# A change to a kernel

A Trainium2 kernel in Tile. Each change is traced through the code before it is run; then its result is given, and at the end why.

## The inputs

From the reference program:

~~~python
D_MODEL = 1024
BATCH = 1
SEQ = 2048
DEPTH = 1
N_META = 16
D_MIX = D_MODEL
D_CONV = D_MIX // 2
CONV_WIDTH = 31
GLA_HEADS = 4
GLA_DV = (D_MIX - D_CONV) // GLA_HEADS
GLA_DK = GLA_DV // 2
GLA_GATE_RANK = 16
GLA_TAU = 16.0
CHUNK = 64
D_FF = 4 * D_MODEL
LN_EPS = 1e-5
DEEPNORM_ALPHA = (2.0 * DEPTH) ** 0.25
DEEPNORM_BETA = (8.0 * DEPTH) ** -0.25
SPLIT_SIZES = (D_CONV, D_CONV,
               GLA_HEADS * GLA_DK, GLA_HEADS * GLA_DK,
               GLA_HEADS * GLA_DV, GLA_HEADS * GLA_DV,
               GLA_GATE_RANK)
D_IN = sum(SPLIT_SIZES)
SPLIT_IDX = tuple(int(i) for i in np.cumsum(SPLIT_SIZES)[:-1])
kernel_name = "hymba_conformer_gla_deepnorm"
_first_inputs = setup_inputs
_narrow_inputs = setup_inputs
~~~

The reference program's inputs, by name, type and shape:

~~~text
x: float32 [1, 2048, 1024]
meta_tokens: float32 [16, 1024]
ln_in_g: float32 [1024]
ln_in_b: float32 [1024]
w_in: float32 [1, 1024, 2576]
conv_w: float32 [1, 31, 512]
conv_b: float32 [1, 512]
conv_ln_g: float32 [1, 512]
conv_ln_b: float32 [1, 512]
gate_up: float32 [1, 16, 256]
gate_bias: float32 [1, 256]
gla_norm_g: float32 [1, 128]
w_out: float32 [1, 1024, 1024]
ln1_g: float32 [1, 1024]
ln1_b: float32 [1, 1024]
w_ff1: float32 [1, 1024, 4096]
w_ff2: float32 [1, 4096, 1024]
ln2_g: float32 [1, 1024]
ln2_b: float32 [1, 1024]
~~~

## The kernel

This version passes the check below. Parts that the changes do not touch are left out, as marked.

~~~python
from contextlib import ExitStack
import numpy as np
import concourse.bass as bass
import concourse.tile as tile
from concourse import mybir
from concourse.masks import make_identity
from concourse._compat import with_exitstack
F32 = mybir.dt.float32
F32R = mybir.dt.float32r
BF16 = mybir.dt.bfloat16
I32 = mybir.dt.int32
AF = mybir.ActivationFunctionType
ALU = mybir.AluOpType
P = 128
D = 1024
SEQ = 2048
NMETA = 16
SUB = 512
NSUB = SEQ // SUB
TT = SUB // P
KD = D // P
DCONV = 512
CT = DCONV // P
CW = 31
HALO = CW - 1
NH = 4
DV = 128
CH = 64
NCH = SUB // CH
RANK = 16
TAU = 16.0
DFF = 4096
G = 2
NG = DFF // (P * G)
GP = 4
NGR = NG // GP
ORDER = (1, 7, 5, 6, 2, 3, 4)
EPS = 1e-5
ALPHA = 2.0 ** 0.25
QSCALE = 64.0 ** -0.5
C_VAL, C_GATE, C_Q, C_K, C_V, C_R, C_GD = 0, 512, 1024, 1280, 1536, 2048, 2560
RING = 10
NBN = 2
CONV_LATE = 100
NFR = 10
SM_CW, SM_CB, SM_CG, SM_CLB, SM_GB, SM_GG = 0, 124, 128, 132, 136, 138
SM_N = 139
class Unit:
    __slots__ = ("fn", "loads", "cost")
    def __init__(self, fn, loads=(), cost=5.2):
        self.fn, self.loads, self.cost = fn, list(loads), cost
class Side:
    def __init__(self, gen, n, start, end):
        self.gen, self.n, self.start, self.end = gen, n, start, end
        self.done = 0
        self.over = False
    def step(self, k):
        for _ in range(k):
            if self.over:
                return
            try:
                next(self.gen)
                self.done += 1
            except StopIteration:
                self.over = True
    def finish(self):
        while not self.over:
            self.step(1)
class Program:
    def __init__(self, ring):
        self.ring = ring
        self.units = []
        self.loads = []
        self.slot = {}
        self.sides = []
        self.nxt = self.live = self.now = 0
        self.late = []
    def load(self, fn):
        self.loads.append(fn)
        return len(self.loads) - 1
    def defer(self, n, fn):
        self.late.append((self.now + n, fn))
    def add(self, fn, loads=(), cost=5.2):
        self.units.append(Unit(fn, loads, cost))
    def mark(self):
        return len(self.units)
    def side(self, gen, n, start, end):
        self.sides.append(Side(gen, n, start, end))
    def pre(self, n):
        for _ in range(n):
            self.slot[self.nxt] = self.loads[self.nxt]()
            self.nxt += 1
            self.live += 1
    def emit(self):
# ... lines 95 to 101 left out
        for i, u in enumerate(self.units):
            if i:
                self.pre(min(len(self.loads) - self.nxt, self.ring - self.live))
            for s in self.sides:
                if not s.over and i >= s.start:
                    if i >= s.end:
                        s.finish()
# ... lines 109 to 121 left out
def hymba_kernel(ctx: ExitStack, tc: tile.TileContext, x, meta, ln_in_g, ln_in_b, w_in, small, gate_up,
                 w_out, ln1_g, ln1_b, w1, w2, ln2_g, ln2_b, out):
    nc = tc.nc
    PSUM = bass.MemoryType.PSUM
    cpool = ctx.enter_context(tc.tile_pool(name="cpool", bufs=1))
    xtp = ctx.enter_context(tc.tile_pool(name="xtp", bufs=4))
    wp = ctx.enter_context(tc.tile_pool(name="wp", bufs=RING))
    rawp = ctx.enter_context(tc.tile_pool(name="rawp", bufs=4))
    cvs = ExitStack()
    cv = cvs.enter_context(tc.tile_pool(name="cv", bufs=1, side="right"))
    stp = ctx.enter_context(tc.tile_pool(name="stp", bufs=4))
    dp = ctx.enter_context(tc.tile_pool(name="dp", bufs=1, space=bass.MemoryType.DRAM))
    mmp = ctx.enter_context(tc.tile_pool(name="mmp", bufs=4, space=PSUM))
    tpp = ctx.enter_context(tc.tile_pool(name="tpp", bufs=2, space=PSUM))
    glp = ctx.enter_context(tc.tile_pool(name="glp", bufs=2, space=PSUM))
    ident = cpool.tile([P, P], F32, name="ident")
    make_identity(nc, ident)
    nhalf = cpool.tile([P, NH], F32, name="nhalf")
    nc.vector.memset(nhalf, -0.5)
    sm = cpool.tile([P, SM_N], F32, name="sm")
    s0d = [[dp.tile([P, D], F32, name=f"s0d{s}_{t}") for t in range(TT)] for s in range(NSUB)]
    hd = [[dp.tile([P, HALO + SUB], F32, name=f"hd{s}_{c}") for c in range(CT)] for s in range(NSUB)]
    s1d = [[dp.tile([P, D], F32, name=f"s1d{s}_{t}") for t in range(TT)] for s in range(NSUB)]
    hor = [[[dp.tile([P, GP, SUB], F32, name=f"hor{h}_{g}_{i}") for i in range(7)] for g in range(NGR)]
           for h in range(2)]
    td = {i: [[dp.tile([P, 2, 512], F32, name=f"td{i}_{q}_{u}") for u in range(2)] for q in range(NGR)] for i in (5, 6)}
    a1d = [[dp.tile([P, SUB], F32, name=f"a1d{h}_{g}") for g in range(NFR)] for h in range(2)]
    mixd = [[dp.tile([P, CT, SUB], F32, name=f"mixd{s}_{i}") for i in range(2)] for s in range(NSUB)]
    prog = Program(RING)
    def mm_tile():
        return mmp.tile([P, 512], F32, tag="mm", name="mm")
    def tp_tile():
        return tpp.tile([P, 512], F32, tag="tp", name="tp")
    def gl_tile():
        return glp.tile([P, 512], F32, tag="gl", name="gl")
    def split(hi, lo, src, eng=None):
        nc.scalar.copy(hi, src)
        (eng or nc.vector).tensor_tensor(out=lo, in0=src, in1=hi.bitcast(F32), op=ALU.subtract)
    def load_w(src, nk, eng=None):
        def fn():
            raw = rawp.tile([P, 512], F32, tag="raw", name="raw")
            if nk == 2:
                nc.sync.dma_start(out=raw.rearrange("p (k c) -> p k c", k=2),
                                  in_=src.rearrange("(k p) c -> p k c", p=P))
            else:
                nc.sync.dma_start(out=raw, in_=src)
            sl = wp.tile([P, 2, 512], F32R, tag="w", name="wsl")
            split(sl[:, 0, :], sl[:, 1, :], raw, eng)
            return sl
        return prog.load(fn)
    def loads_ch(w, c0):
        return [load_w(w[k2 * 256:(k2 + 1) * 256, c0:c0 + 256], 2) for k2 in range(KD // 2)]
    def loads_tok(w, c0):
        return [load_w(w[k * P:(k + 1) * P, c0:c0 + 512], 1) for k in range(KD)]
    def rstd_of(out_, var, n):
        p = out_.shape[0]
        nc.vector.tensor_scalar(out=out_, in0=var, scalar1=EPS, scalar2=None, op0=ALU.add)
        nc.gpsimd.tensor_tensor(out=out_, in0=out_, in1=nhalf[:p, :n], op=ALU.pow)
    def stats_bn(t, p=P):
        st = stp.tile([P, 2, 6], F32, tag="bn", name="bn")
        for c in range(2):
            nc.vector.bn_stats(st[:p, c], t[:p, c * 512:(c + 1) * 512])
        mv = stp.tile([P, 2], F32, tag="mv", name="mv")
        nc.vector.bn_aggr(mv[:p], st[:p])
        nm = stp.tile([P, 1], F32, tag="nm", name="nm")
        nc.vector.tensor_scalar(out=nm[:p], in0=mv[:p, 0:1], scalar1=-1.0, scalar2=None, op0=ALU.mult)
        rs = stp.tile([P, 1], F32, tag="rs", name="rs")
        rstd_of(rs[:p], mv[:p, 1:2], 1)
        return nm, rs
    def stats_act(t, sums, pool, tag):
        nm = stp.tile([P, 1], F32, tag="nm", name="nm")
        if sums is None:
            sums = stp.tile([P, 1], F32, tag="sm", name="sm1")
# ... lines 195 to 199 left out
        junk = pool.tile([P, D], BF16, tag=tag, name="junk", **({} if pool is rawp else {"bufs": 2}))
        sq = stp.tile([P, 1], F32, tag="sq", name="sq")
        nc.scalar.activation(junk, t, AF.Square, bias=nm, accum_out=sq)
        rs = stp.tile([P, 1], F32, tag="rs", name="rs")
        nc.vector.tensor_scalar(out=rs, in0=sq, scalar1=1.0 / D, scalar2=EPS, op0=ALU.mult, op1=ALU.add)
        nc.gpsimd.tensor_tensor(out=rs, in0=rs, in1=nhalf[:, :1], op=ALU.pow)
        return nm, rs
    def ln_apply(t, st, g, b, p=P):
        nm, rs = st
        for c in range(2):
            sl = t[:p, c * 512:(c + 1) * 512]
            nc.vector.scalar_tensor_tensor(out=sl, in0=sl, scalar=nm[:p], in1=g[:p, c * 512:(c + 1) * 512],
                                           op0=ALU.add, op1=ALU.mult)
            nc.vector.scalar_tensor_tensor(out=sl, in0=sl, scalar=rs[:p], in1=b[:p, c * 512:(c + 1) * 512],
                                           op0=ALU.mult, op1=ALU.add)
            yield
    def transpose_split(t, dst, tt):
        for half in range(2):
            ps = tp_tile()
            for j in range(4):
                k = half * 4 + j
                nc.tensor.transpose(ps[:, j * P:(j + 1) * P], t[:, k * P:(k + 1) * P], ident)
            pv = ps.rearrange("p (k t) -> p k t", k=4)
            split(dst[half][:, :, 0, tt * P:(tt + 1) * P], dst[half][:, :, 1, tt * P:(tt + 1) * P], pv)
            yield
    def xt_pair():
        return [xtp.tile([P, 4, 2, SUB], F32R, tag="xt", name="xt") for _ in range(2)]
    def xs(pair, k, hl):
        return pair[k // 4][:, k % 4, hl, :]
    class NS:
        pass
    A = NS()
    xt = {}
    mixes = ExitStack()
    pa = mixes.enter_context(tc.tile_pool(name="pa", bufs=1, reuse_waits="tile"))
    A.g = pa.tile([P, D], F32, name="lng")
    A.b = pa.tile([P, D], F32, name="lnb")
    xin = {}
    def load_x(s, tt):
        t = xin[s, tt] = pa.tile([P, D], F32, tag="xin", name="xin", bufs=2)
        nc.sync.dma_start(out=t, in_=x[s * SUB + tt * P:s * SUB + (tt + 1) * P, :])
    def prep_tile(s, tt):
        if s or tt == 0:
            load_x(s, tt)
        t = xin[s, tt]
        if s == 0 and tt == 0:
            nc.sync.dma_start(out=A.g, in_=ln_in_g.partition_broadcast(P))
            nc.sync.dma_start(out=A.b, in_=ln_in_b.partition_broadcast(P))
        yield
        st = stats_bn(t) if s == 0 and tt < NBN else stats_act(t, None, pa, "sg")
        if s == 0 and tt == 0:
            prog.pre(4)
            load_x(0, 1)
# ... lines 253 to 255 left out
        yield from transpose_split(t, xt[s], tt)
        if s == 0 and tt == 0:
            prog.pre(RING - 4)
            consts()
    def prep(s):
        xt[s] = xt_pair()
        for tt in range(TT):
            yield from prep_tile(s, tt)
    PREP_N = TT * 6
    msk = pa.tile([P, P], F32, name="msk")
    rst = pa.tile([P, NCH, CH], F32, name="rst")
    gup = pa.tile([P, 256], F32R, name="gup")
    i2 = pa.tile([2 * NMETA, P], F32, name="i2")
    qbd = [pa.tile([P, 2, SUB], F32, name=f"qbd{p}") for p in range(2)]
    at = [pa.tile([P, NH, P], F32, name=f"at{i}") for i in range(2)]
    S = [pa.tile([P, 2, 256], F32, name=f"S{i}") for i in range(2)]
    wgd = pa.tile([P, KD * 32 + 96], F32R, name="wgd")
    xtm = None
    def consts():
        nc.sync.dma_start(out=sm, in_=small)
        gur = pa.tile([P, 256], F32, tag="t2", name="gur")
# ... lines 277 to 280 left out
        graw = pa.tile([P, KD, RANK], F32, tag="kx", name="graw", bufs=2)
# ... lines 282 to 295 left out
    def prep_meta():
        t = pa.tile([P, D], F32, tag="xin", name="xm", bufs=2)
# ... lines 298 to 300 left out
        m = cv.tile([P, KD * 32 + 96], F32R, tag="cy", name="xtm")
        nc.vector.tensor_copy(m[:, KD * 32:], qbd[0][:, 0, :96])
        ps = tp_tile()
        for k in range(KD):
            nc.tensor.transpose(ps[:, k * NMETA:(k + 1) * NMETA], t[:NMETA, k * P:(k + 1) * P],
# ... lines 306 to 310 left out
    def meta_matmul(mov, n):
        ps = gl_tile()
        for k in range(KD):
            ms = mov(k)
            for i, mv in enumerate(ms):
                nc.tensor.matmul(ps[:, :n], xtm[:, k * 32:k * 32 + P], mv, start=(k == 0 and i == 0),
                                 stop=(k == KD - 1 and i == len(ms) - 1))
        um = pa.tile([2 * NMETA, 512], F32, tag="t2", name="um")
        nc.scalar.copy(um[:, :n], ps[:2 * NMETA, :n])
        return um
    def meta_channels(um, c0):
        ps = gl_tile()
        nc.tensor.matmul(ps[:, :NMETA], um[:, c0:c0 + P], i2[:, :NMETA], start=True, stop=True)
        return ps
    def ch_matmul(ps, ws, m, mov):
        for k in range(KD):
            wsl = prog.slot[ws[k // 2]]
            wh = wsl[:, 0, (k % 2) * 256 + m * P:(k % 2) * 256 + (m + 1) * P]
            wl = wsl[:, 1, (k % 2) * 256 + m * P:(k % 2) * 256 + (m + 1) * P]
            nc.tensor.matmul(ps, wh, mov(k, 0), start=(k == 0), stop=False)
            nc.tensor.matmul(ps, wh, mov(k, 1), start=False, stop=False)
            nc.tensor.matmul(ps, wl, mov(k, 0), start=False, stop=(k == KD - 1))
    def gate_copy(ps_gd, n):
        gd = pa.tile([P, SUB], F32R, tag="h", name="gd", bufs=2)
        nc.scalar.copy(gd[:32, :n], ps_gd[:32, :n])
        nc.vector.tensor_tensor(out=gd[32:64, :n], in0=ps_gd[:32, :n], in1=gd[:32, :n].bitcast(F32),
                                op=ALU.subtract)
        nc.scalar.copy(gd[64:96, :n], ps_gd[:32, :n])
        return gd
    def gate_chain(gd, n, nch, cl, meta_):
        res = []
        for p in range(2):
            zp = mm_tile()
            nc.tensor.matmul(zp[:, :n], gup[:96, p * P:(p + 1) * P], gd[:96, :n], start=True, stop=True)
            r = NS()
            if meta_:
                ta, tb, tc_ = [pa.tile([P, NMETA], F32, tag=f"m{i}", name=f"m{i}", bufs=2) for i in range(3)]
            else:
                ta, tb, tc_ = [pa.tile([P, SUB], F32, tag=f"e{i}", name=f"e{i}", bufs=2) for i in range(1, 4)]
            r.e1, r.e3, r.e2 = ta, tb, tc_
            ta, tb = ta[:, :n], tb[:, :n]
            nc.scalar.activation(ta, zp[:, :n], AF.Identity, bias=sm[:, SM_GB + p:SM_GB + p + 1])
# ... lines 353 to 356 left out
        with tc.issue_after(pre.ins):
            for r in res:
                for f, kw in ((AF.Exp, dict(scale=-1.0)), (AF.Ln, dict(bias=1.0))):
                    nc.scalar.activation(r.e3[:, :n], r.e3[:, :n], f, **kw)
        for r in res:
            nc.vector.scalar_tensor_tensor(out=r.e1, in0=r.e1, scalar=0.0, in1=r.e3, op0=ALU.min, op1=ALU.subtract)
            nc.vector.tensor_tensor_scan(out=r.e2, data0=rst.rearrange("p c t -> p (c t)")[:, :n], data1=r.e1,
                                         initial=0.0, op0=ALU.mult, op1=ALU.add)
            bv = r.e2.rearrange("p (c t) -> p c t", t=cl)
            nc.vector.tensor_tensor(out=r.e3.rearrange("p (c t) -> p c t", t=cl),
                                    in0=bv[:, :, cl - 1:cl].broadcast_to([P, nch, cl]), in1=bv, op=ALU.subtract)
            nc.scalar.activation(r.e3, r.e3, AF.Exp, scale=1.0 / TAU)
            if not meta_:
                nc.scalar.activation(r.e1, r.e2, AF.Exp, scale=1.0 / TAU)
                nc.scalar.activation(r.e2, r.e2, AF.Exp, scale=-1.0 / TAU)
                r.d = pa.tile([P, NCH], F32, tag="d", name="d", bufs=4)
                r.dt = pa.tile([P, NCH // 2], F32, tag="dt", name="dt", bufs=4)
                nc.vector.tensor_copy(r.d, r.e1.rearrange("p (c t) -> p c t", t=CH)[:, :, CH - 1])
                dv = r.d.rearrange("p (c two) -> p c two", two=2)
                nc.vector.tensor_tensor(out=r.dt, in0=dv[:, :, 0], in1=dv[:, :, 1], op=ALU.mult)
        return res
    W = {}
    def win_units(s):
        w = W[s] = NS()
        w.h = [None] * CT
        def gd_unit():
            ps = mm_tile()
            for k in range(KD):
                for hl in range(2):
                    nc.tensor.matmul(ps, wgd[:, k * 32:k * 32 + P], xs(xt[s], k, hl),
                                     start=(k == 0 and hl == 0), stop=(k == KD - 1 and hl == 1))
            gd = gate_copy(ps, SUB)
            def rest():
                w.e = gate_chain(gd, SUB, NCH, CH, False)
            prog.defer(1, rest)
            if s == 0:
                um = meta_matmul(lambda k: [wgd[:, k * 32:k * 32 + P]], P)
                def rest_m():
                    w.em = gate_chain(gate_copy(meta_channels(um, 0), NMETA), NMETA, 1, NMETA, True)
                prog.defer(1, rest_m)
        def tok_mm(ps, wsl, k, tt):
            xh = xs(xt[s], k, 0)[:, tt * P:(tt + 1) * P]
            xl = xs(xt[s], k, 1)[:, tt * P:(tt + 1) * P]
            nc.tensor.matmul(ps, xh, wsl[:, 0, :], start=(k == 0), stop=False)
            nc.tensor.matmul(ps, xh, wsl[:, 1, :], start=False, stop=False)
            nc.tensor.matmul(ps, xl, wsl[:, 0, :], start=False, stop=(k == KD - 1))
        def tok_units(c0, evac, spread=False):
            ls = loads_tok(w_in, c0)
            st = NS()
            def unit(k):
                if k == 0:
                    st.ps = [gl_tile() if spread and tt < 2 else mm_tile() for tt in range(TT)]
                for tt in range(TT):
                    tok_mm(st.ps[tt], prog.slot[ls[k]], k, tt)
                    if k == KD - 1:
                        evac(tt, st.ps[tt])
            for k in range(KD):
                prog.add(lambda k=k: unit(k), [ls[k]], 2.6)
        def first_units(c0, evac):
            nonlocal xtm
            ls = [load_w(w_in[k * P:(k + 1) * P, c0:c0 + 512], 1) for k in range(KD)]
            def unit(tt):
                for _ in prep_tile(0, tt):
                    pass
                if 0 < tt + 1 < TT - 1:
                    load_x(0, tt + 2)
                ps = mm_tile()
                for k in range(KD):
                    tok_mm(ps, prog.slot[ls[k]], k, tt)
                evac(tt, ps)
            def unit_meta():
                nonlocal xtm
                xtm = prep_meta()
                um = meta_matmul(lambda k: [prog.slot[ls[k]][:, hl, :] for hl in range(2)], 512)
                pv = gl_tile()
                nc.tensor.matmul(pv, i2, um, start=True, stop=True)
                w.vm = pa.tile([P, 512], F32, tag="og", name="vm")
                nc.scalar.copy(w.vm, pv)
# ... lines 435 to 439 left out
        def v_evac(tt, ps):
            w.v[tt] = pa.tile([P, 512], F32, tag="v", name="v", bufs=4)
            nc.scalar.copy(w.v[tt], ps)
        def r_evac(tt, ps):
            sg = pa.tile([P, 512], F32, tag="sg", name="sg", bufs=2)
            nc.scalar.activation(sg, ps, AF.Sigmoid)
            w.r[tt] = pa.tile([P, 512], F32, tag="r", name="r", bufs=4)
            nc.vector.tensor_tensor(out=w.r[tt], in0=ps, in1=sg, op=ALU.mult)
        def ch_units(c0, evac, evac_m=None):
            ls = loads_ch(w_in, c0)
            def unit(m):
                if evac_m is not None and m == 1:
                    um = meta_matmul(lambda k: [prog.slot[ls[k // 2]][:, hl, (k % 2) * 256:(k % 2 + 1) * 256]
                                                for hl in range(2)], 256)
                ps = mm_tile()
                ch_matmul(ps, ls, m, lambda k, hl: xs(xt[s], k, hl))
                evac(m, ps)
                if evac_m is not None and m == 1:
                    def rest():
                        for q in range(2):
                            evac_m(q, meta_channels(um, q * P))
                    prog.defer(1, rest)
            return [(lambda m=m: unit(m), ls, 5.2) for m in range(2)]
        w.kx = [None, None]
        w.kdt = [None, None]
        def q_evac(p, ps):
            e = w.e[p]
            nc.vector.scalar_tensor_tensor(out=e.e1, in0=ps, scalar=QSCALE, in1=e.e1, op0=ALU.mult, op1=ALU.mult)
            for h in range(2):
                nc.scalar.copy(qbd[p][h * 64:(h + 1) * 64, h, :], e.e1[h * 64:(h + 1) * 64, :])
            qo = e.e1.rearrange("p (c two t) -> p c two t", two=2, t=CH)[:, :, 1, :]
            de = e.d.rearrange("p (c two) -> p c two", two=2)[:, :, 0:1]
            nc.vector.tensor_tensor(out=qo, in0=qo, in1=de.broadcast_to([P, NCH // 2, CH]), op=ALU.mult)
        def k_evac(p, ps):
            e = w.e[p]
            nc.vector.tensor_tensor(out=e.e2, in0=ps, in1=e.e2, op=ALU.mult)
            nc.vector.tensor_tensor(out=e.e3, in0=ps, in1=e.e3, op=ALU.mult)
            kx = w.kx[p] = pa.tile([P, SUB], F32, tag="kx", name="kx", bufs=2)
            pat = "p (c two t) -> p c two t"
            kxv = kx.rearrange(pat, two=2, t=CH)
            kdv = e.e3.rearrange(pat, two=2, t=CH)
            nc.scalar.copy(kxv[:, :, 0, :], kdv[:, :, 0, :])
            nc.scalar.copy(kxv[:, :, 1, :], e.e2.rearrange(pat, two=2, t=CH)[:, :, 1, :])
            do = e.d.rearrange("p (c two) -> p c two", two=2)[:, :, 1:2]
            nc.vector.tensor_tensor(out=kdv[:, :, 0, :], in0=kdv[:, :, 0, :],
                                    in1=do.broadcast_to([P, NCH // 2, CH]), op=ALU.mult)
            def rest():
                tp = tp_tile()
                for c in range(TT):
                    nc.tensor.transpose(tp[:, c * P:(c + 1) * P], e.e3[:, c * P:(c + 1) * P], ident)
                w.kdt[p] = pa.tile([P, TT, P], F32, tag="kdt", name="kdt", bufs=2)
                nc.scalar.copy(w.kdt[p].rearrange("p c d -> p (c d)"), tp)
            prog.defer(0, rest)
        def km_evac(p, ps):
            e = w.em[p]
            kd = pa.tile([P, P], F32, tag="sg", name="kdm", bufs=2)
            nc.vector.memset(kd, 0.0)
            nc.vector.tensor_tensor(out=kd[:, :NMETA], in0=ps[:, :NMETA], in1=e.e3[:, :NMETA], op=ALU.mult)
            tp = tp_tile()
            nc.tensor.transpose(tp[:, :P], kd, ident)
            kt = pa.tile([P, P], F32, tag="h", name="ktm", bufs=2)
            nc.scalar.copy(kt, tp[:, :P])
            sp = gl_tile()
            nc.tensor.matmul(sp[:, :256], kt, w.vm[:, p * 256:(p + 1) * 256], start=True, stop=True)
            for h in range(2):
                nc.vector.tensor_copy(S[0][h * 64:(h + 1) * 64, p, h * P:(h + 1) * P],
                                      sp[h * 64:(h + 1) * 64, h * P:(h + 1) * P])
        sig = {}
        def gate_evac(i, m, ps):
            ct = i * 2 + m
            sig[ct] = pa.tile([P, SUB], F32, tag="sg", name="sig", bufs=2)
            nc.scalar.activation(sig[ct], ps, AF.Sigmoid)
        def val_evac(i, m, ps):
            ct = i * 2 + m
            h = pa.tile([P, SUB], F32, tag="h", name="h", bufs=2)
            nc.vector.tensor_tensor(out=h, in0=ps, in1=sig[ct], op=ALU.mult)
            nc.sync.dma_start(out=hd[s][ct][:, HALO:], in_=h)
            if s:
                hdone.add((s, ct))
            if s + 1 < NSUB:
                nc.sync.dma_start(out=hd[s + 1][ct][:, :HALO], in_=h[:, SUB - HALO:])
        sigm = {}
        def gatem_evac(i, m, ps):
            ct = i * 2 + m
            sigm[ct] = pa.tile([P, NMETA], F32, tag="sgm", name="sgm", bufs=2)
            nc.scalar.activation(sigm[ct], ps[:, :NMETA], AF.Sigmoid)
        def valm_evac(i, m, ps):
            ct = i * 2 + m
            h = pa.tile([P, HALO], F32, tag="hm", name="hm", bufs=2)
            nc.vector.memset(h[:, :HALO - NMETA], 0.0)
            nc.vector.tensor_tensor(out=h[:, HALO - NMETA:], in0=ps[:, :NMETA], in1=sigm[ct], op=ALU.mult)
            nc.sync.dma_start(out=hd[0][ct][:, :HALO], in_=h)
            hdone.add((0, ct))
        def gate_val():
            for i in range(2):
                mk = lambda f, i=i: (lambda m, ps: f(i, m, ps))
                gu = ch_units(C_GATE + i * 256, mk(gate_evac), mk(gatem_evac) if s == 0 else None)
                vu = ch_units(C_VAL + i * 256, mk(val_evac), mk(valm_evac) if s == 0 else None)
                for m in range(2):
                    prog.add(*gu[m])
                    prog.add(*vu[m])
            w.gv_end = prog.mark()
        if s == 0:
            first_units(C_V, v_evac)
            gate_val()
        else:
            gate_val()
            tok_units(C_V, v_evac)
        w.gd = prog.mark()
        prog.add(gd_unit, cost=4.5)
        tok_units(C_R, r_evac, True)
        if s == NSUB - 1:
            prog.add(lambda: mix_load(0), cost=0.01)
        for u in ch_units(C_K, k_evac, km_evac if s == 0 else None):
            prog.add(*u)
        for u in ch_units(C_Q, q_evac):
            prog.add(*u)
    def gla(s):
        w = W[s]
        for c in range(TT):
            a = gl_tile().rearrange("p (h c) -> p h c", h=NH)
            lo, hi = c * P, c * P + CH
            for p in range(2):
                nc.tensor.matmul(a[:, 2 * p:2 * p + 2, :CH], w.e[p].e2[:, lo:lo + P], qbd[p][:, :, lo:hi],
                                 start=True, stop=True)
                nc.tensor.matmul(a[:, 2 * p:2 * p + 2, CH:], w.kx[p][:, lo:lo + P], qbd[p][:, :, hi:hi + CH],
                                 start=True, stop=True)
            yield
            ats = at[c % 2]
            nc.vector.copy_predicated(ats, msk.bitcast(I32).rearrange("p (a c) -> p a c", a=1)
                                      .broadcast_to([P, NH, P]), a)
            yield
            sin, sout = S[c % 2], S[(c + 1) % 2]
            ds_ = gl_tile().rearrange("p (a e) -> p a e", a=2)
            for p in range(2):
                nc.tensor.matmul(ds_[:, p, :], w.kdt[p][:, c, :], w.v[c][:, p * 256:(p + 1) * 256],
                                 start=True, stop=True)
            o = gl_tile()
            for p in range(2):
                nc.tensor.matmul(o[:, p * 256:(p + 1) * 256], w.e[p].e1[:, lo:lo + P], sin[:, p, :],
                                 start=(p == 0), stop=False)
            for h in range(NH):
                nc.tensor.matmul(o[:, h * P:(h + 1) * P], ats[:, h, :], w.v[c][:, h * P:(h + 1) * P],
                                 start=False, stop=(h == NH - 1))
            yield
            for p in range(2):
                for h in range(2):
                    rows, cols = slice(h * 64, (h + 1) * 64), slice(h * P, (h + 1) * P)
                    nc.vector.scalar_tensor_tensor(out=sout[rows, p, cols], in0=sin[rows, p, cols],
                                                   scalar=w.e[p].dt[rows, c:c + 1], in1=ds_[rows, p, cols],
                                                   op0=ALU.mult, op1=ALU.add)
            yield
            og = pa.tile([P, 512], F32, tag="og", name="og")
            ss = stp.tile([P, NH], F32, tag="ss", name="ss")
            for h in range(NH):
                nc.scalar.activation(og[:, h * P:(h + 1) * P], o[:, h * P:(h + 1) * P], AF.Square, scale=float(DV) ** -0.5,
                                     accum_out=ss[:, h:h + 1])
            rr = stp.tile([P, NH], F32, tag="rr", name="rr")
            rstd_of(rr, ss, NH)
            yield
            while w.r[c] is None:
                yield
            for h in range(NH):
                sl = slice(h * P, (h + 1) * P)
                nc.vector.scalar_tensor_tensor(out=og[:, sl], in0=o[:, sl], scalar=rr[:, h:h + 1],
                                               in1=w.r[c][:, sl], op0=ALU.mult, op1=ALU.mult)
            yield
            tp = tp_tile()
            for h in range(NH):
                nc.tensor.transpose(tp[:, h * P:(h + 1) * P], og[:, h * P:(h + 1) * P], ident)
            go = pa.tile([P, 512], F32, tag="go", name="go", bufs=1)
            nc.scalar.activation(go, tp, AF.Identity, scale=sm[:, SM_GG:SM_GG + 1])
            nc.sync.dma_start(out=mixd[s][1][:, :, lo:lo + P], in_=go.rearrange("p (h t) -> p h t", h=NH))
            yield
    GLA_N = TT * 7
    hdone = set()
    def conv(s):
        accs = []
        for ct in range(CT):
            while (s, ct) not in hdone:
                yield
            h = cv.tile([P, HALO + SUB], F32, tag="hin", name="hin", bufs=2)
            nc.sync.dma_start(out=h, in_=hd[s][ct])
            acc = cv.tile([P, SUB], F32, tag="cacc", name="cacc", bufs=4)
            wc = lambda j: sm[:, SM_CW + ct * CW + j:SM_CW + ct * CW + j + 1]
            nc.scalar.activation(acc, h[:, 0:SUB], AF.Identity, bias=sm[:, SM_CB + ct:SM_CB + ct + 1], scale=wc(0))
            yield
            for j in range(1, CW):
                nc.vector.scalar_tensor_tensor(out=acc, in0=h[:, j:j + SUB], scalar=wc(j), in1=acc,
                                               op0=ALU.mult, op1=ALU.add)
                yield
            accs.append(acc)
        for tt in range(TT):
            tp = tp_tile()
            for ct in range(CT):
                nc.tensor.transpose(tp[:, ct * P:(ct + 1) * P], accs[ct][:, tt * P:(tt + 1) * P], ident)
            st = stp.tile([P, 1, 6], F32, tag="cbn", name="cbn")
            nc.vector.bn_stats(st[:, 0], tp)
            mv = stp.tile([P, 2], F32, tag="mv", name="mv")
            nc.vector.bn_aggr(mv, st)
            rs = stp.tile([P, 1], F32, tag="rs", name="rs")
            rstd_of(rs, mv[:, 1:2], 1)
            nm = stp.tile([P, 1], F32, tag="nm", name="nm")
            nc.vector.scalar_tensor_tensor(out=nm, in0=mv[:, 0:1], scalar=-1.0, in1=rs, op0=ALU.mult, op1=ALU.mult)
            yield
            n = cv.tile([P, 512], F32, tag="cn", name="cn", bufs=2)
            nc.scalar.activation(n, tp, AF.Identity, bias=nm[:, 0:1], scale=rs[:, 0:1])
            tb = tp_tile()
            for ct in range(CT):
                nc.tensor.transpose(tb[:, ct * P:(ct + 1) * P], n[:, ct * P:(ct + 1) * P], ident)
            yield
            y = cv.tile([P, 512], F32, tag="cy", name="cy", bufs=1)
            for ct in range(CT):
                nc.scalar.activation(y[:, ct * P:(ct + 1) * P], tb[:, ct * P:(ct + 1) * P], AF.Identity,
                                     bias=sm[:, SM_CLB + ct:SM_CLB + ct + 1], scale=sm[:, SM_CG + ct:SM_CG + ct + 1])
            sg = cv.tile([P, 512], F32, tag="cn", name="csg", bufs=2)
            nc.scalar.activation(sg, y, AF.Sigmoid)
            nc.vector.tensor_tensor(out=y, in0=y, in1=sg, op=ALU.mult)
            nc.sync.dma_start(out=mixd[s][0][:, :, tt * P:(tt + 1) * P], in_=y.rearrange("p (c t) -> p c t", c=CT))
            yield
    CONV_N = CT * CW + TT * 3
    def later(gen, offset):
        while True:
            with tc.high_priority(offset=-offset):
                try:
                    next(gen)
                except StopIteration:
                    return
            yield
    B = NS()
    def open_b():
        for sd in prog.sides:
            if sd.end <= m_wout:
                sd.finish()
        mixes.close()
        B.pool = ctx.enter_context(tc.tile_pool(name="pb", bufs=1, reuse_waits="tile"))
        for nm_, src in (("g1", ln1_g), ("b1", ln1_b)):
            t = B.pool.tile([P, D], F32, name=nm_)
            nc.sync.dma_start(out=t, in_=src.partition_broadcast(P))
            setattr(B, nm_, t)
    def load_ln2():
        B.pool = ctx.enter_context(tc.tile_pool(name="pb2", bufs=1, side="right", reuse_waits="tile"))
        for nm_, src in (("g2", ln2_g), ("b2", ln2_b)):
            t = B.pool.tile([P, D], F32, name=nm_)
            nc.sync.dma_start(out=t, in_=src.partition_broadcast(P))
            setattr(B, nm_, t)
    def phase_pool(name, side):
        st = ExitStack()
        return st, st.enter_context(tc.tile_pool(name=name, bufs=1, side=side, reuse_waits="tile"))
    def open_w():
        B.ws, B.w = phase_pool("pw", "right")
    def open_f1():
        B.fs, B.f1 = phase_pool("pf1", "left")
    def close_w():
        B.ws.close()
    def open_h():
        B.ws.close()
        B.hs, B.h = phase_pool("ph", "right")
    def open_x():
        B.hs.close()
        B.xs, B.x = phase_pool("px", "right")
    def open_f2():
        B.fs.close()
        B.as_, B.acc = phase_pool("pacc", "left")
    def close_x():
        B.xs.close()
    def close_f2():
        B.as_.close()
    st1 = {}
    mx = {}
    def mix_load(s):
        mx[s] = xt_pair()
        for k in range(KD):
            raw = rawp.tile([P, 512], F32, tag="raw", name="mraw")
            nc.sync.dma_start(out=raw, in_=mixd[s][k // CT][:, k % CT, :])
            split(xs(mx[s], k, 0), xs(mx[s], k, 1), raw)
    wacc = {}
    def acc_load(s):
        for tt in range(TT):
            a = wacc[s, tt] = B.w.tile([P, D], F32, tag="wacc", name="wacc", bufs=4)
            nc.sync.dma_start(out=a, in_=s0d[s][tt])
    def wout_units(s, late=None):
        sums = {}
        def post(tt):
            a = wacc[s, tt]
            for _ in ln_apply(a, stats_act(a, sums[tt], rawp, "raw"), B.g1, B.b1):
                pass
            nc.sync.dma_start(out=s1d[s][tt], in_=a)
            if tt == 0:
                st1[s] = xt_pair()
            for _ in transpose_split(a, st1[s], tt):
                pass
        prog.add(lambda: acc_load(s), cost=0.01)
        for c in range(2):
            ls = loads_tok(w_out, c * 512)
            st = NS()
            def unit(k, c=c, ls=ls, st=st):
                if k == 0:
                    st.ps = [gl_tile() if tt < 2 else mm_tile() for tt in range(TT)]
                wsl = prog.slot[ls[k]]
                for tt in range(TT):
                    xh = xs(mx[s], k, 0)[:, tt * P:(tt + 1) * P]
                    xl = xs(mx[s], k, 1)[:, tt * P:(tt + 1) * P]
                    nc.tensor.matmul(st.ps[tt], xh, wsl[:, 0, :], start=(k == 0), stop=False)
                    nc.tensor.matmul(st.ps[tt], xh, wsl[:, 1, :], start=False, stop=False)
                    nc.tensor.matmul(st.ps[tt], xl, wsl[:, 0, :], start=False, stop=(k == KD - 1))
                    if k == KD - 1:
                        a = wacc[s, tt][:, c * 512:(c + 1) * 512]
                        if c == 0:
                            sums[tt] = stp.tile([P, 2], F32, tag="sums", name="sums", bufs=12)
                        nc.vector.scalar_tensor_tensor(out=a, in0=a, scalar=ALPHA, in1=st.ps[tt],
                                                       op0=ALU.mult, op1=ALU.add, accum_out=sums[tt][:, c:c + 1])
                if k == KD - 1 and c == 1:
                    for tt in range(TT):
                        if late is not None:
# ... lines 755 to 759 left out
    def back_units(half, stats, X):
        a, b = 2 * half, 2 * half + 1
        ps = {}
        def norm(tt):
            t = wacc[b, tt]
            yield from ln_apply(t, stats[tt], B.g1, B.b1)
            nc.sync.dma_start(out=s1d[b][tt], in_=t)
        def turn(tt):
            t = wacc[b, tt]
            ps[tt] = []
            for h in range(2):
                p_ = (tp_tile if tt % 2 else gl_tile)()
                for j in range(4):
                    k = h * 4 + j
                    nc.tensor.transpose(p_[:, j * P:(j + 1) * P], t[:, k * P:(k + 1) * P], ident)
                ps[tt].append(p_.rearrange("p (k t) -> p k t", k=4))
        def forms(tt):
            cols = slice(tt * P, (tt + 1) * P)
            p1, p2 = ps[tt]
            hl = lambda i: [X[i][:, :, j, cols] for j in range(2)]
            rd = lambda i: [x.bitcast(F32) for x in hl(i)]
            sub = lambda o, x, y: nc.vector.tensor_tensor(out=o, in0=x, in1=y, op=ALU.subtract)
            add = lambda o, x, y: nc.vector.tensor_tensor(out=o, in0=x, in1=y, op=ALU.add)
            split(*hl(3), p2)
            t1 = rawp.tile([P, 4, P], F32, tag="raw", name="t1")
# ... lines 785 to 788 left out
            t3 = rawp.tile([P, 4, P], F32, tag="raw", name="t3")
# ... lines 790 to 801 left out
        for i in (3, 5, 7):
            X[i] = B.f1.tile([P, 4, 2, SUB], F32R, name=f"x{i}")
        for i in (6, 4):
            X[i] = xtp.tile([P, 4, 2, SUB], F32R, tag="xt", name=f"x{i}")
# ... lines 806 to 814 left out
    BACK_N = TT * 6
    def ff1s_units(half, stats, f2):
        X, a1, h11 = {}, {}, {}
        def op_slot(src):
            sl = wp.tile([P, 4, 2, P], F32R, tag="w", name="wop")
            split(sl[:, :, 0, :], sl[:, :, 1, :], src)
            return sl
        def front_load(g, i):
            def fn():
                raw = rawp.tile([P, 4, P], F32, tag="raw", name="raw")
                nc.sync.dma_start(out=raw, in_=w1[(i - 1) * 512:i * 512, g * G * P:g * G * P + P]
                                  .rearrange("(k p) c -> p k c", p=P))
                return op_slot(raw)
            return prog.load(fn)
        def main_loads(g):
            r = {}
            def raw_fn(j):
                def fn():
                    t = r[j] = wp.tile([P, 4, 2 * P], F32, tag="w", name="w1r")
                    nc.sync.dma_start(out=t, in_=w1[j * 512:(j + 1) * 512, g * G * P:(g + 1) * G * P]
                                      .rearrange("(k p) c -> p k c", p=P))
                    return t
                return fn
            def op_fn(i):
                def fn():
# ... lines 840 to 842 left out
                    if i == 6:
                        r.s3 = rawp.tile([P, 4, P], F32, tag="raw", name="s3")
# ... lines 845 to 860 left out
        def order(g):
            return (6, 5, 7, 3, 4) if g < NFR else (1, 6, 2, 5, 7, 3, 4)
        def product(ps, sl, i, start):
            for k in range(4):
                wh, wl = sl[:, k, 0, :], sl[:, k, 1, :]
                nc.tensor.matmul(ps, wh, X[i][:, k, 0, :], start=start and k == 0, stop=False, skip_group_check=not start)
                nc.tensor.matmul(ps, wh, X[i][:, k, 1, :], start=False, stop=False, skip_group_check=not start)
                nc.tensor.matmul(ps, wl, X[i][:, k, 0, :], start=False, stop=(k == 3), skip_group_check=not start)
        def put(g, i, t, late=False):
            o = hor[half][g // GP][i - 1][:, g % GP, :]
            if late:
                prog.defer(1, lambda: nc.sync.dma_start(out=o, in_=t))
            else:
                nc.scalar.dma_start(out=o, in_=t)
        def square(t, src):
            nc.scalar.activation(t, src, AF.Relu)
            nc.scalar.activation(t, t, AF.Square)
        bank = {}
        front = [True]
        def reload(g):
            a1[g] = B.f1.tile([P, SUB], F32, tag="a1", name="a1", bufs=5)
            nc.sync.dma_start(out=a1[g], in_=a1d[half][g])
            h11[g] = B.f1.tile([P, SUB], F32, tag="h11", name="h11", bufs=3)
            nc.sync.dma_start(out=h11[g], in_=hor[half][g // GP][0][:, g % GP, :])
        def main_start():
            front[0] = False
            open_h()
            reload(0)
        def unit(g, i, l):
            if i in (1, 6, 5):
                bank[{1: "a", 6: "b", 5: "c"}[i]] = gl_tile() if i == 6 else mm_tile()
            ps = bank[{1: "a", 2: "a", 6: "b", 7: "b", 4: "b", 5: "c", 3: "c"}[i]]
            product(ps, prog.slot[l], i, i in (1, 6, 5))
            tt_ = lambda o, x, y, op=ALU.add: nc.vector.tensor_tensor(out=o, in0=x, in1=y, op=op)
            st = bank
            if g + 1 < NFR and not front[0] and i == 6:
                reload(g + 1)
            if i == 1:
                a1[g] = B.f1.tile([P, SUB], F32, tag="a1", name="a1", bufs=5)
# ... lines 900 to 902 left out
            elif i == 2:
                h11[g] = B.f1.tile([P, SUB], F32, tag="h11", name="h11", bufs=3)
                square(h11[g], ps)
                put(g, 1, h11[g])
            elif i == 6:
                st["u2"] = B.h.tile([P, SUB], F32, tag="h2", name="u2", bufs=8)
                tt_(st["u2"], a1[g], ps)
            elif i == 5:
                st["p5"] = B.h.tile([P, SUB], F32, tag="h2", name="p5", bufs=8)
# ... lines 912 to 917 left out
            elif i == 3:
# ... lines 919 to 921 left out
                s3 = B.h.tile([P, SUB], F32, tag="h2", name="s3", bufs=8)
                tt_(s3, h11[g], a21, ALU.subtract)
                put(g, 7, s3, True)
                tt_(a21, a21, st["p5"])
                put(g, 5, a21, True)
                tt_(h11[g], a21, h11[g], ALU.subtract)
                put(g, 6, h11[g], True)
            else:
                tt_(a1[g], a1[g], ps)
                square(a1[g], a1[g])
                put(g, 2, a1[g])
                s4 = B.h.tile([P, SUB], F32, tag="h2", name="s4", bufs=8)
                tt_(s4, a1[g], h11[g], ALU.subtract)
                put(g, 3, s4, True)
        def back():
            yield from back_units(half, stats, X)
# ... lines 938 to 943 left out
        def init():
            X[1], X[2] = st1[2 * half]
        prog.units[s0].fn = (lambda f: lambda: (init(), f()))(prog.units[s0].fn)
        for g in range(NG):
            ls = main_loads(g)
            for i in order(g):
                if i == 4 and g == NG - 1:
                    ff2_units(half, f2)
                    f2.head()
# ... lines 953 to 955 left out
    def op_tile(n):
        if n % 5 == 4:
            return B.x.tile([P, GP, 2, SUB], F32R, tag="ox", name="ox")
        return xtp.tile([P, GP, 2, SUB], F32R, tag="xt", name="op")
    def ff2_units(half, f2):
        seq = [(i, q) for i in ORDER for q in range(NGR)]
        lt, rt, accs, slots, stage, bank, res = {}, {}, {}, {}, {}, {}, {}
        count = [0]
        def nxt():
            count[0] += 1
            return op_tile(count[0] - 1)
        def raw_left(n):
            if n < len(seq):
                i, q = seq[n]
                if n == 0:
                    stage[n] = [B.f1.tile([P, 1, SUB], F32, tag="a1", name="lr", bufs=5) for _ in range(GP)]
                else:
                    stage[n] = [B.acc.tile([P, 2, SUB], F32, tag="lr", name="lr", bufs=4) for _ in range(GP // 2)]
                w = GP // len(stage[n])
                for u, t in enumerate(stage[n]):
                    nc.sync.dma_start(out=t, in_=hor[half][q][i - 1][:, u * w:(u + 1) * w])
        def load_left(n):
            if n < len(seq):
                i, q = seq[n]
                lt[n] = nxt()
                w = GP // len(stage[n])
                for u, r in enumerate(stage[n]):
                    o = lt[n][:, u * w:(u + 1) * w]
                    split(o[:, :, 0, :], o[:, :, 1, :], r)
        def raw_right(q, nm_, u):
            def fn():
                t = wp.tile([P, 2, 512], F32, tag="w", name="wr")
                if nm_[0] == "t":
                    nc.sync.dma_start(out=t, in_=td[int(nm_[1])][q][u])
                else:
                    r0 = (q * GP + 2 * u) * G * P
                    j, k = int(nm_[0]) - 1, int(nm_[1]) - 1
                    blk = w2[r0:r0 + 2 * G * P, k * 512:(k + 1) * 512]
                    nc.sync.dma_start(out=t, in_=blk.rearrange("(a j p) c -> j p a c", a=2, j=2)[j])
                return t
            return prog.load(fn)
# ... lines 997 to 1000 left out
        def right(n):
            i, q = seq[n]
            rt[n] = nxt()
            for u in range(2):
                ops = [prog.slot[l] for l in slots[n][u]]
                x = ops[0]
                if len(ops) == 2:
                    nc.vector.tensor_tensor(out=x, in0=x, in1=ops[1], op=ALU.subtract)
                split(rt[n][:, 2 * u:2 * u + 2, 0, :], rt[n][:, 2 * u:2 * u + 2, 1, :], x)
                if half == 0 and i in td:
                    nc.scalar.dma_start(out=td[i][q][u], in_=x)
        def add_right(n):
            if n < len(seq):
                i, q = seq[n]
                slots[n] = [[raw_right(q, nm_, u) for nm_ in parts[i]] for u in range(2)]
                prog.add(lambda: right(n), slots[n][0] + slots[n][1], 0.01)
        def start():
            for tt in range(TT):
                accs[tt] = a = NS()
                a.c = B.acc.tile([P, 4, 512], F32, tag="c", name="ac", bufs=4)
                a.slot = {1: a.c[:, 0], 6: a.c[:, 1], 7: a.c[:, 2], 5: a.c[:, 3]}
                a.a = a.c.rearrange("p k c -> p (k c)")[:, :D]
                a.b = a.c.rearrange("p k c -> p (k c)")[:, D:]
            fin[half] = accs
        def acc1(o, a, b, sc, to):
            nc.vector.scalar_tensor_tensor(out=o, in0=a, scalar=sc, in1=b, op0=ALU.mult, op1=ALU.add, accum_out=to)
        def res_load(tt):
            res[tt] = []
            for j in range(4):
                r = rawp.tile([P, 512], F32, tag="raw", name="res")
                nc.sync.dma_start(out=r, in_=s1d[2 * half + j // 2][tt][:, (j % 2) * 512:(j % 2 + 1) * 512])
                res[tt].append(r)
        def res_add(tt):
            x = accs[tt]
            x.sa = stp.tile([P, 2], F32, tag="sums", name="sums", bufs=12)
            x.sb = stp.tile([P, 2], F32, tag="sums", name="sums", bufs=12)
            for j in range(4):
                acc1(x.c[:, j], res[tt][j], x.c[:, j], ALPHA, x.sb[:, 1:2] if j == 3 else None)
        n_res = ORDER.index(2) * NGR
        def unit(n, tt):
            i, q = seq[n]
            if tt == 0 and n == 0:
                start()
            if q == 0:
                bank[tt] = mm_tile()
            ps = bank[tt]
            cols = slice(tt * P, (tt + 1) * P)
            for p in range(GP):
                lh, ll = lt[n][:, p, 0, cols], lt[n][:, p, 1, cols]
                ends = dict(stop=(q == NGR - 1 and p == GP - 1))
                nc.tensor.matmul(ps, lh, rt[n][:, p, 0, :], start=(q == 0 and p == 0), stop=False)
                nc.tensor.matmul(ps, lh, rt[n][:, p, 1, :], start=False, stop=False)
                nc.tensor.matmul(ps, ll, rt[n][:, p, 0, :], start=False, **ends)
            if tt == 1 and 0 <= n - n_res < TT:
                res_add(n - n_res)
            if tt == 2 and 0 <= n + 1 - n_res < TT:
                res_load(n + 1 - n_res)
            if half and i == 4 and q < 2 and tt >= 2:
                for _ in ln2(2, 2 * q + tt - 2):
                    pass
# ... lines 1061 to 1071 left out
            else:
                o, to = {2: (x.c[:, 0], x.sa[:, 0:1]), 3: (x.c[:, 1], x.sa[:, 1:2]), 4: (x.c[:, 2], x.sb[:, 0:1])}[i]
                acc1(o, o, ps, 1.0, to)
                if half and i == 4:
                    for _ in ln2(3, tt):
                        pass
        def head():
            prog.add(lambda: raw_left(0), cost=0.01)
            prog.add(lambda: load_left(0), cost=0.01)
            add_right(0)
        def body():
            z = lambda f, *a: prog.add(lambda: f(*a), cost=0.01)
            for n in range(len(seq)):
# ... lines 1085 to 1091 left out
                add_right(n + 1)
                if n == len(seq) - 1 and half == 0:
                    z(mix_load, 2)
                if half and n == len(seq) - 2:
                    for m, tt in ((0, 0), (0, 1), (1, 0), (1, 1), (0, 2), (0, 3), (1, 2), (1, 3)):
                        prog.add(lambda n=n + m, tt=tt: unit(n, tt), cost=2.7)
                    break
                for tt in range(TT):
                    prog.add(lambda n=n, tt=tt: unit(n, tt), cost=2.7)
                    if tt == 1:
                        z(load_left, n + 2 if n else 1)
                    if n == 0 and tt == 3:
                        z(load_left, 2)
                        z(raw_left, 3)
        f2.head, f2.body = head, body
    def ff_units(half, stats=None):
        f2 = NS()
        ff1s_units(half, stats, f2)
        mark = prog.mark()
        f2.body()
        return mark
    fin = {}
    def ln2(s, tt):
        x = fin[s // 2][tt]
        a, sm_ = (x.b, x.sb) if s % 2 else (x.a, x.sa)
        st = stats_act(a, sm_, rawp, "raw")
        yield
        yield from ln_apply(a, st, B.g2, B.b2)
        rows = out[s * SUB + tt * P:s * SUB + (tt + 1) * P, :]
        if s == NSUB - 1:
            for c in range(2):
                nc.sync.dma_start(out=rows[:, c * 512:(c + 1) * 512], in_=a[:, c * 512:(c + 1) * 512])
        else:
            nc.sync.dma_start(out=rows, in_=a)
    def ln2_sub(s):
        for tt in range(TT):
            yield from ln2(s, tt)
# ... lines 1129 to 1171 left out
def kernel(**inputs):
# ... lines 1173 to 1186 left out
    ]
    nc = _bacc.Bacc("TRN2", target_bir_lowering=False, num_devices=1, dynamic_dma_scratch_size=1024)
    arrays, args = {}, []
    for name, a in ins:
        a = np.ascontiguousarray(a)
        arrays[f"in_{name}_dram"] = a
        args.append(nc.dram_tensor(f"in_{name}_dram", a.shape, mybir.dt.from_np(a.dtype), kind="ExternalInput").ap())
    args.append(nc.dram_tensor("out_0_dram", (SEQ, D), F32, kind="ExternalOutput").ap())
# ... lines 1195 to 1199 left out
~~~

## The check

Each version is built for the chip and then run in the instruction-level simulator with its race detector on. The run must end, and the outputs must be finite and agree with the reference within bounds. A version can fail by a data race, a semaphore race, a deadlock, NaN or inf, wrong values, a read of memory that it has not written, or a refusal by the build. The simulator fills memory that was never written with NaN and refuses most reads of bytes that still belong to an earlier tile. Tile gives a tile its slot at its first write; tiles of one tag take their slots in the order in which the code first writes them, while other ready work may be reordered; a deadlock over slots is found when the kernel is built.

## Change 1, to the kernel above

~~~diff
--- before.py
+++ after.py
@@ -572,12 +572,16 @@
             sin, sout = S[c % 2], S[(c + 1) % 2]
             ds_ = gl_tile().rearrange("p (a e) -> p a e", a=2)
             for p in range(2):
-                nc.tensor.matmul(ds_[:, p, :], w.kdt[p][:, c, :], w.v[c][:, p * 256:(p + 1) * 256],
-                                 start=True, stop=True)
+                for h in range(2):
+                    rows, cols = slice(h * 64, (h + 1) * 64), slice(h * P, (h + 1) * P)
+                    nc.tensor.matmul(ds_[rows, p, cols], w.kdt[p][:, c, rows], w.v[c][:, (2 * p + h) * P:(2 * p + h + 1) * P],
+                                     start=True, stop=True)
             o = gl_tile()
             for p in range(2):
-                nc.tensor.matmul(o[:, p * 256:(p + 1) * 256], w.e[p].e1[:, lo:lo + P], sin[:, p, :],
-                                 start=(p == 0), stop=False)
+                for h in range(2):
+                    rows, cols = slice(h * 64, (h + 1) * 64), slice(h * P, (h + 1) * P)
+                    nc.tensor.matmul(o[:, (2 * p + h) * P:(2 * p + h + 1) * P], w.e[p].e1[rows, lo:lo + P], sin[rows, p, cols],
+                                     start=(p == 0 and h == 0), stop=False)
             for h in range(NH):
                 nc.tensor.matmul(o[:, h * P:(h + 1) * P], ats[:, h, :], w.v[c][:, h * P:(h + 1) * P],
                                  start=False, stop=(h == NH - 1))
~~~

### Trace

1. Hunks.
- Hunk 1a: the two `ds_[:, p, :]` matmuls (K=128, M=128, N=256) become four, writing `ds_[rows, p, cols]` from `w.kdt[p][:, c, rows]` and a 128-column slice of `w.v[c]` (K=128, M=64, N=128). One `gl` bank of `glp` (bufs=2), all `start=True, stop=True`.
- Hunk 1b: the two `o[:, p*256:(p+1)*256]` matmuls become four, with `w.e[p].e1[rows, lo:lo + P]` stationary and `sin[rows, p, cols]` moving (K=64, M=128, N=128). One `gl` bank, `start` only for p=0, h=0. No tag, tile count or explicit semaphore changes.

2. `ds_` indices. The bank is viewed as [128, 2, 256].
- p=0,h=0: partitions 0-63, flat columns 0-127, `v` 0:128.
- p=0,h=1: partitions 64-127, columns 128-255, `v` 128:256.
- p=1,h=0: partitions 0-63, columns 256-383, `v` 256:384.
- p=1,h=1: partitions 64-127, columns 384-511, `v` 384:512.
`w.kdt[p]` is [P, TT, P], written whole by `nc.scalar.copy(w.kdt[p].rearrange("p c d -> p (c d)"), tp)`, so c=0..3 is in range. These are the diagonal blocks of the old product.

3. Is an unwritten part of `ds_` read? The only reader is `in1=ds_[rows, p, cols]` with the same `rows, cols`. It takes exactly the four blocks of step 2.

4. Does each `start=True` on `ds_` spoil an earlier block? The Trainium skill, "PSUM — Partial Sum Buffer", states that a first matmul clears the written-bits of the bank on its quadrants and leaves the data. Each block is a single matmul and nothing accumulates afterwards, so the values stand. The four matmuls all contract over partitions 0-127. They differ in column tile, with output starts 0 and 64. The same page allows column tiles in one bank on disjoint partitions. The pairs that share partitions are the same tile position and follow program order.

5. `o` values. Old block for head (p,h): the sum over 128 rows of `e1[:, lo:lo+128]` against `sin[:, p, h*128:(h+1)*128]`. New block: the sum over rows h*64..h*64+63 only. The printed writers of `S`, `tensor_copy(S[0][h * 64:(h + 1) * 64, p, h * P:(h + 1) * P], ...)` and `out=sout[rows, p, cols]`, fill only those diagonal blocks. The initial fill of the other blocks is not among the printed lines (`consts` is partly left out). The new reads touch a subset of the old bytes: c=0 reads `S[0]`, c=1 `S[1]`, c=2 `S[0]`, c=3 `S[1]`, each written by `km_evac` or the previous trip.

6. `o` written-bits. p=0,h=0 has M=128 and `start=True`, clearing the bank on all four quadrants and writing columns 0-127. The next three, with `start=False`, find clear bits at 128-255, 256-383 and 384-511 and overwrite. The four `ats` matmuls then add onto set bits. In program order the arithmetic is right.

7. Operand legality in 1b. `e1[rows]` and `sin[rows]` start on the same partition, 0 or 64, with 64 partitions each. Both are F32 in SBUF and the output starts at PSUM partition 0. The Trainium skill, "TensorE: Matmul & The Clock Gate", ties the row tile position to the operands' start partition, at 0, 32, 64 or 96. The positions are legal: (0,0) for h=0 and (64,0) for h=1.

8. Neighbours on TensorE in 1b. Sequence for any c:
- row tile 0 into `o[:, 0:128]`
- row tile 64 into `o[:, 128:256]`
- row tile 0 into `o[:, 256:384]`
- row tile 64 into `o[:, 384:512]`
`o = gl_tile()` is [128, 512] F32, 2048 bytes a partition, one bank. Every write covers partitions 0-127, all four quadrants. Do two row tiles write one bank and quadrant together? The TensorE page states that matmuls in distinct row groups run concurrently, starting about 4 ns apart. Start and end in program order do not prevent overlap. The PSUM page states that different row tiles may not access one bank at the same time, that software must synchronise them, and that the collision is raised at 4 or more fp32 columns. N is 128 here, and disjoint columns do not help.

9. Does anything order them? The four calls stand back to back with no `yield`, wait or other instruction between them. Tile gives two TensorE instructions queue order only, which does not cover row tiles. Matmul (0,1) shares its input `sin` with (0,0) as a read, which creates no dependency between the two. The old code used all 128 rows in every matmul into `o`, so this pairing is new. It first appears in `gla(0)` at c=0 and recurs in all 4 × 4 trips.

10. Remaining places. `gl_tile()` is still called three times a trip in the same order, so slot rotation is unchanged. No space grows and no wait was removed.

11. Weighing. Indices, coverage and accumulation close in steps 2 to 7. The unordered writes of row tiles 0 and 64 into the bank of `o` exist on every schedule. The forecast is a PSUM bank conflict reported as a data race at the first `gla` trip; a refusal of the same pattern at build time is the lesser possibility.

Verdict before the run: it fails with a data race (chance of passing: 22 in 100).

### Result

The version failed with a data race.

~~~text
PsumBankConflict: PSUM bank conflict (core 0): PE WRITE(gl_1826) and the earlier PE WRITE(gl_1826) both use PSUM bank 7, partitions 0-31, and nothing orders them: the earlier instruction is PE instruction #757 and engine PE is only synchronized with PE instructions through #728. PSUM collision: two Tensor Engine matmuls from different row tiles (stationary operands at SBUF partitions 0 and 64, tiling mode 64x128) write the same PSUM bank quadrant (partitions 0-127 and 0-127) without ordering. The PE array runs different row tiles of one tiling mode concurrently; on trn2 this is NRT error 1004 (PSUM_COLLISION) at 4 or more fp32 columns per matmul and silently wrong sums at 1-2 columns.
Prior Instruction I-1827 :  PE Matmult wait:S[DVE_49]>=255 out=[dt.float32@gl_1826_set:[[512, 128], [1, 128]]] in=[dt.float32@S0_253_set:[[512, 64], [1, 128]], dt.float32@e1_1265_set:[[512, 64], [1, 128]]] start_tensor_calc=True stop_tensor_calc=False tile_size=(64, 128) tile_position=(0, 0) 
Current Instruction I-1828 :  PE Matmult out=[dt.float32@gl_1826_set+128:[[512, 128], [1, 128]]] in=[dt.float32@S0_253_set+32896:[[512, 64], [1, 128]], dt.float32@e1_1265_set+32768:[[512, 64], [1, 128]]] start_tensor_calc=False stop_tensor_calc=False tile_size=(64, 128) tile_position=(64, 0) 
~~~

## Trying a fix

Steps 8 and 9 found it: I-1827 (rows 0-63) and I-1828 (rows 64-127) both write `gl_1826`, bank 7. All eight banks are taken, so no bank is free to split `o`. The repair keeps all four blocks per head but contracts each over 128 rows.

~~~diff
--- before.py
+++ after.py
@@ -580,6 +580,6 @@
             for p in range(2):
                 for h in range(2):
-                    rows, cols = slice(h * 64, (h + 1) * 64), slice(h * P, (h + 1) * P)
-                    nc.tensor.matmul(o[:, (2 * p + h) * P:(2 * p + h + 1) * P], w.e[p].e1[rows, lo:lo + P], sin[rows, p, cols],
+                    cols = slice(h * P, (h + 1) * P)
+                    nc.tensor.matmul(o[:, (2 * p + h) * P:(2 * p + h + 1) * P], w.e[p].e1[:, lo:lo + P], sin[:, p, cols],
                                      start=(p == 0 and h == 0), stop=False)
             for h in range(NH):
~~~

Every matmul into `o` now takes partitions 0-127, one row tile, so queue order suffices. The reads of `sin` are again those of the passing version, whose other blocks are likely zeroed in left-out lines. The first matmul still clears the bank once. The remaining risk is a fault in the four `ds_` blocks, but they precede the reported pair in the same trip and drew no message. Tags, slots and space are unchanged, so passing is very likely. Chance of passing: 91 in 100.

The patched version passed the check.

The run confirms that full-row operands remove the conflict in `o` and that the `ds_` blocks pass beside them; it was not run on a chip. The patch cures the fault but gives up the 64-row contraction of hunk 1b. "so no bank is free to split `o`" does not follow: the pools reserve all eight banks, yet `tp_tile()` gives a [P, 512] tile in a bank other than those of `gl`. The forecast's zeroed blocks were a guess at left-out lines.

## Why change 1 failed

The rule is in the Trainium skill, "PSUM — Partial Sum Buffer": different row tiles may not write one bank at the same time, and software must separate them. Before the change every matmul into `o` used all 128 rows, one row tile, so queue order sufficed. A chip would be harmed (not run): at 128 fp32 columns, above the threshold of 4, that page reports collision error 1004.

The trace in hindsight. Step 8 decided it, with step 9 finding no ordering between row tiles 0 and 64; both steps hold. The message confirms the place that step 9 named, the (0,0) and (0,1) pair. It settles step 11's doubt: the build accepted the pattern and the simulator reported the conflict. The patched version keeps the four `ds_` matmuls, which agrees with steps 2 to 4 for the check; on a chip, not run. Step 5 noted that the fill of the off-diagonal blocks of `S` is not printed. The patched version reads those blocks again, as the version before the change did.

To carry over. When a change splits a matmul along the contraction so that its operands start at different partitions, list the bank and quadrants that each piece writes. Pieces from different row tiles that share a bank and quadrant can collide even on disjoint columns. Give each row tile its own PSUM tile, or separate the writes by a wait.
